# A change to a kernel

A Trainium2 kernel in raw Bass. Each change is traced through the code before it is run; then its result is given, and at the end why.

## The inputs

From the reference program:

~~~python
D_MODEL = 1024
BATCH = 1
SEQ = 256
DEPTH = 2
CTX_LEN = 256
GRID_W = 64
N_EVEN = (DEPTH + 1) // 2
N_ODD = DEPTH // 2
EPS = 1e-6
MLA_HEADS = 8
QK_NOPE = 64
QK_ROPE = 32
QK_HEAD = QK_NOPE + QK_ROPE
V_HEAD = 64
Q_LORA = 384
KV_LORA = 256
ROPE_BASE = 10000.0
Q_BLOCK = 128
FNET_GROUPS = 4
FNET_GROUP_W = 128
FNET_W = FNET_GROUPS * FNET_GROUP_W
CONF_GROUPS = 4
CONF_W = 512
CONF_WIDTH = 31
SC_W = 512
SC_WIDTH = 3
D_FF = -(-8 * D_MODEL // (3 * 256)) * 256
EVEN_KV_END = Q_LORA + KV_LORA + QK_ROPE
EVEN_IN = EVEN_KV_END + FNET_W
EVEN_MIX = MLA_HEADS * V_HEAD + FNET_W
ODD_IN = 2 * CONF_W + 3 * SC_W
ODD_MIX = CONF_W + SC_W
DEPTH_2 = 1
N_MIXERS = 2
N_MOD = 6
NORM_EPS = 1e-6
NA_HEADS = 16
NA_HEAD_DIM = D_MODEL // NA_HEADS
NA_WIN_H = 8
NA_WIN_W = 16
HY_FILTER_WIDTH = 64
HY_EMB_DIM = 33
HY_BANDS = (HY_EMB_DIM - 1) // 2
HY_SHORT_WIDTH = 3
HY_DECAY_TARGET = 1e-2
HY_SHORT_DECAY_PCT = 0.3
HY_LONG_DECAY_PCT = 1.5
D_FF_2 = 2816
FFN_CONV_WIDTH = 3
def setup_inputs(seed=0):
    out = dict(first_inputs(seed))
    for name, value in second_inputs(seed + 1).items():
        if name != "x":
            out[name + "_2"] = value
    return out
def setup_inputs(seed=0):
    import zlib
    import numpy as np
    out = dict(_drawn_inputs(seed))
    spreads = {}
    factors = {'ctx': 4.611,
     'a_q_ln_g': 8.0,
     'a_kv_ln_g': 8.0,
     'a_w_uq': 2.678,
     'a_w_uk': 2.957,
     'a_q_norm_g': 8.0,
     'a_k_norm_g': 8.0,
     'b_conf_dw_b': 8.0,
     'b_conf_ln_g': 7.388,
     'b_conf_ln_b': 8.0,
     'l0_norm1_2': 8.0,
     'l0_na_q_gain_2': 8.0,
     'l0_na_k_gain_2': 8.0,
     'l0_na_rpb_2': 8.0,
     'l0_ffn_conv_b_2': 31.669,
     'l0_norm2_2': 8.0}
    for name, (base, spread) in spreads.items():
        noise = np.random.default_rng([zlib.crc32(name.encode()), seed]).standard_normal(out[name].shape)
        drawn = base * np.exp(spread * noise) if base else spread * noise
        out[name] = jnp.asarray(drawn.astype(out[name].dtype))
    for name, factor in factors.items():
        out[name] = (out[name] * factor).astype(out[name].dtype)
    return out
~~~

## The kernel

This version passes the check below. Parts that the changes do not touch are left out, as marked.

~~~python
import math
from contextlib import ExitStack
import numpy as np
import concourse.bass as bass
from concourse import mybir
P = 128
D = 1024
KT = D // P
T = 256
F_FF = 2816
FT = F_FF // P
EPS = 1e-6
LAYERS = 3
MODS = 6 * KT
MLA_H, NOPE, ROPE_D, QK, VH = 8, 64, 32, 96, 64
QL_T, KVL_T, FN_T = 3, 2, 4
CONF_K, SC_K, CG = 31, 3, 4
NA_H, NA_D, GRID_W, WIN = 16, 64, 64, 16
ROWS = T // GRID_W
# ... lines 20 to 25 stand in the diff
LEAD = 4
PROBS = 3
# ... lines 28 to 35 stand in the diff
W_FF0 = W_OUT0 + KT
W_IN1, N_IN1 = W_FF0 + 3 * FT, 20
W_OUT1 = W_IN1 + N_IN1
# ... lines 39 to 53 left out
RAW_STREAM = [g for g in STREAM if g != STREAM[3]]
# ... lines 55 to 58 left out
def sums_before(g):
    return sum(n < g for n in SUM_GROUPS)
# ... lines 61 to 67 left out
def ada_issue_table():
    at = {RING + 2: 18, RING + 3: 20}
    at.update({14: 21, 17: 23, 18: 25, 19: 28, 20: 30, 21: 37, 22: 38, 23: 39, 24: 40, 25: 44})
    for w0, sums, first, cap in ((W_FF0, FF0_SUMS, 40, 92), (W_FF1, FF1_SUMS, 88, 116)):
# ... lines 72 to 87 left out
def columns(sizes):
    out, at = {}, 0
    for name, n in sizes:
        out[name] = (at, at + n)
        at += n
    return out, at
PARAMS, N_PARAMS = columns([
    ("c", LAYERS * KT * 2), ("ada_b", LAYERS * MODS), ("norm1", LAYERS * KT), ("norm2", LAYERS * KT),
    ("q_ln", QL_T), ("kv_ln", KVL_T), ("q_norm", 1), ("k_norm", 1), ("k_nope", 1),
    ("conf_dw", CG * CONF_K), ("conf_b", CG), ("ln_g", CG), ("ln_b", CG), ("sc_dw", CG * SC_K),
# ... lines 98 to 104 stand in the diff
    + [(("qk", i), 8) for i in range(UNITS)])
SQ_ORDER = (0, 1, 5, 2, 3, 4, 6, 7)
STAT_ORDER = ([("norm", 0), ("norm", 1), "kv", ("mq", 0), ("mq", 1), ("mk", 0), ("mk", 1), ("mk", 2), ("mk", 3), ("norm", 5), ("norm", 2), ("norm", 3), ("conf", 0),
               ("conf", 1),
               ("norm", 4), ("norm", 6)] + [("qk", i) for i in range(UNITS)] + [("norm", 7)])
def constant_table():
    t = np.zeros((P, N_CONSTS), np.float32)
    def put(name, a):
        c0, _ = CONSTS[name]
        t[:a.shape[0], c0:c0 + a.shape[1]] = a
    put("ident", np.eye(P))
    put("ones", np.ones((P, 1)))
    row = np.arange(P)[:, None]
# ... lines 118 to 122 left out
    inv = np.float32(10000.0) ** (-np.arange(per_axis, dtype=np.float32) / np.float32(per_axis))
    n = np.arange(T)
    row, col = (n // GRID_W).astype(np.float32), (n % GRID_W).astype(np.float32)
    ang = np.concatenate([row[:, None] * inv, col[:, None] * inv], axis=1).astype(np.float32)
    cos, sin = np.zeros((P, T), np.float32), np.zeros((P, T), np.float32)
    cos[NOPE:QK] = np.concatenate([np.cos(ang), np.cos(ang)], axis=1).T
    sin[QK:] = np.concatenate([-np.sin(ang), np.sin(ang)], axis=1).T
    put("rope", cos + sin)
    by_tile = lambda a: a.reshape(2, P, ROPE_D).transpose(1, 0, 2).reshape(P, 2 * ROPE_D)
    put("q_cos", by_tile(np.concatenate([np.cos(ang), np.cos(ang)], axis=1)))
    put("q_sin", by_tile(np.concatenate([-np.sin(ang), np.sin(ang)], axis=1)))
    c = np.arange(P)
    w = 2 * np.pi * np.outer(c, c) / P
    put("dft_c", np.concatenate([np.cos(w), np.sin(w)], axis=1))
    w = 2 * np.pi * (np.outer(n, n) % T) / T
# ... lines 138 to 147 stand in the diff
    ALU, ACT, AX = mybir.AluOpType, mybir.ActivationFunctionType, mybir.AxisListType
    MUL, ADD, SUB = ALU.mult, ALU.add, ALU.subtract
    ctx = ExitStack()
    with ctx:
        def sb(name, shape, dt=fp):
            return ctx.enter_context(nc.sbuf_tensor(name, shape, dt))
        def sem(name):
            return ctx.enter_context(nc.semaphore(name))
# ... lines 156 to 158 left out
        a_raw = sb("a_raw", [P, AGRP, BLK])
        xT = sb("xT", [P, KT, T])
        h_hi = sb("h_hi", [P, KT, 2 * T + 2], fr)
        h_lo = sb("h_lo", [P, KT, 2 * T + 2], fr)
# ... lines 163 to 166 left out
        gain = sb("gain", [P, KT])
# ... lines 168 to 173 left out
        o_unit = ada_s[:].rearrange("p (b t) -> p b t", b=2)
# ... lines 175 to 177 left out
        tmp = big[:, 4096:6144].rearrange("p (k t) -> p k t", k=KT)
        keysT = big[:, 0:4096].rearrange("p (h t) -> p h t", h=8)
        querT = big[:, 4096:6144].rearrange("p (h t) -> p h t", h=8)
        vals = sb("vals", [P, 4, D])
        work = sb("work", [P, (PROBS + 4) * 512])
        prob = work[:, 0:PROBS * 512].rearrange("p (b t) -> p b t", b=PROBS)
        probT = work[:, PROBS * 512:].rearrange("p (b e k t) -> p b e k t", b=2, e=2, k=4)
        nmax = sb("nmax", [P, 32])
# ... lines 186 to 192 left out
        bank = [ctx.enter_context(nc.psum_tensor(f"bank{i}", [P, 2 * T], fp)) for i in range(8)]
# ... lines 194 to 196 left out
        def cc(name, lo=0, hi=None):
            c0, c1 = CONSTS[name]
            return con[:, c0 + lo:(c1 if hi is None else c0 + hi)]
        ident, ones = cc("ident"), cc("ones")
# ... lines 201 to 210 left out
        q_cos, q_sin = (cc(name).rearrange("p (t d) -> p t d", t=2) for name in ("q_cos", "q_sin"))
# ... lines 212 to 219 left out
        confp = vals[:, 0:2, :].rearrange("p a b -> p (a b)")[:, 0:CG * 288].rearrange("p (g t) -> p g t", g=CG)
        cacc = vals[:, 2, :].rearrange("p (g t) -> p g t", g=CG)
        ccen = vals[:, 3, :].rearrange("p (g t) -> p g t", g=CG)
        tap = work[:, 1536:1536 + TAP_RING * T].rearrange("p (b t) -> p b t", b=TAP_RING)
        csq = work[:, 512:1536].rearrange("p (g t) -> p g t", g=CG)
        h_whole = ([vals[:, 0:2, :].rearrange("p a b -> p (a b)")[:, 1152 + k * T:1152 + (k + 1) * T] for k in range(3)]
                   + [big[:, 3104:3104 + T]] + [tmp[:, k, :] for k in range(4, KT)])
        scp = big[:, 2048:2048 + CG * 264].rearrange("p (g t) -> p g t", g=CG)
        sacc = big[:, 4096:4096 + CG * T].rearrange("p (g t) -> p g t", g=CG)
        bias = sb("bias", [P, BIASES, GRID_W, DRS])
# ... lines 230 to 240 stand in the diff
        taps = sb("taps", [P, 2, 4])
        SCALED = T + 2
        s_hi = [h_hi[:, k, T:T + SCALED] for k in range(KT)]
        s_lo = [h_lo[:, k, T:T + SCALED] for k in range(KT)]
# ... lines 245 to 248 left out
        first_gate, first_up = (vals[:, 1, e * 512:(e + 1) * 512].rearrange("p (b t) -> p b t", b=2) for e in range(2))
# ... lines 250 to 254 left out
        a_loaded = [sem(f"a_loaded{i}") for i in range(AGRP)]
        fourth_loaded = [sem(f"fourth_group_loaded{i}") for i in range(AGRP)]
        hi_done, split_done, w_used = sem("w_hi_done"), sem("w_split_done"), sem("w_used")
        a_used = sem("ada_block_used")
        full = [sem(f"bank{i}_full") for i in range(8)]
# ... lines 260 to 267 left out
        ada_summed, sum_mods = sem("ada_block_summed"), sem("summed_mods_ready")
        ctx_summed = sem("ada_block_summed_for_context")
        krsq_ready, kr_taken, rope_ready = sem("rope_sq"), sem("rope_taken"), sem("rope_ready")
        tmp_ready, hhi_ready, hlo_ready = sem("norm_scaled"), sem("h_hi_ready"), sem("h_lo_ready")
# ... lines 272 to 275 left out
        f1_ready, o_hi, o_lo = sem("dft1_ready"), sem("mix_hi"), sem("mix_lo")
# ... lines 277 to 285 left out
        nmax_ready, exp_ready, rinv_ready, pT_ready, pv_done, o_copied, o_normed = (
            sem("nmax_ready"), sem("exp_ready"), sem("row_sums_inverted"), sem("probT_ready"), sem("pv_done"),
            sem("heads_copied"), sem("heads_normed"))
        sg_ready, conf_ready, cen_ready, csq_ready = (
            sem("sigmoid_ready"), sem("gated"), sem("centred"), sem("centred_sq"))
# ... lines 291 to 297 stand in the diff
        pT_other = sem("probT_ready_by_vector")
        dve_seq, act_seq = sem("dve_step"), sem("act_step")
# ... lines 300 to 305 left out
        tiles, last_taken, made_count = {}, [None] * 8, [0] * 8
# ... lines 307 to 315 left out
            place_tile(("sum", name), b, (root_ready, STAT_ORDER.index(name) + 1))
# ... lines 317 to 319 left out
                place_tile(("inv", n), 2, (inv_copied, 1))
# ... lines 321 to 323 left out
                place_tile(("inv", n), n // 2 + 1, (first_inv, n // 2))
                return
            place_stat(("norm", n), 7)
            place_tile(("inv", n), {1: 4, 6: 6}.get(n, 5), (tmp_ready, KT * (n + 1)))
# ... lines 328 to 330 left out
            place_tile(("columns", g), (3, 4)[n % 2] if n < 4 else 6, (mod_ready, n + 1), (ada_turned, n + 1))
# ... lines 332 to 342 left out
        place_tile(("sum", "ql"), 5, (q_biased, 1))
# ... lines 344 to 349 left out
        place_tile("rope", 2, (k_row_copied, 1))
# ... lines 351 to 371 left out
                place_tile((name, "sc", n), (7, 0, 1, 6)[n % 4], (exp_ready, at0 + n + 1))
# ... lines 373 to 391 left out
                place_tile(("inv", 5), 6, (tmp_ready, KT * 6))
# ... lines 393 to 406 left out
        for half in range(2):
            place_tile(("csum", half), 4, (cen_ready, half + 1))
            place_stat(("conf", half), 5)
            place_tile(("inv", "conf", half), 5, (cn_ready, half + 1))
# ... lines 411 to 435 left out
        def write_tile(pe, name):
            b, _, before = tiles[name]
# ... lines 438 to 452 left out
        NORMS = [("x", T, 0, 0, 0), ("c", 0, 1, 0, 0), ("x", 0, 0, 0, 1), ("x", T, 0, 1, 0),
                 ("x", 0, 0, 1, 1), ("c", T, 1, 2, 0), ("x", 0, 0, 2, 0), ("x", T, 0, 2, 1)]
        UPDATES = [0, 0, 1, 2, 3, 4, 4, 5]
# ... lines 456 to 465 left out
        def _(sp):
# ... lines 467 to 473 left out
            def ada_to(n):
                while ada_next[0] < n:
                    m = ada_next[0]
                    s, g = m % AGRP, STREAM[m // AGRP]
                    if g not in RAW_STREAM:
                        sp.dma_start(vals[:, s, :], ada[AGRP * g + s]).then_inc(fourth_loaded[s], 16)
                    else:
                        at = RAW_STREAM.index(g)
                        old = RAW_STREAM[at - 1] if at else -1
                        if old in ROW_GROUPS:
                            sp.wait_ge(a_used, AGRP * row_place(old) + s + 1)
                        elif old >= 0:
                            sp.wait_ge(ada_summed, AGRP * sums_before(old) + s + 1)
                        if g == 34:
                            sp.wait_ge(bias_used, NA_H)
                        sp.dma_start(a_raw[:, s, :], ada[AGRP * g + s]).then_inc(a_loaded[s], 16)
# ... lines 490 to 510 left out
            for pair in range(KT // 2):
                tiles_of = slice(2 * pair, 2 * pair + 2)
# ... lines 513 to 515 left out
        @block.gpsimd
        def _(pool):
            nc.gpsimd.memset(eps[:], EPS).then_inc(const_ready, 1)
# ... lines 519 to 529 stand in the diff
                    pool.wait_ge(*squared(n, k))
                    nc.gpsimd.tensor_tensor(v[:, 0, :], v[:, 0, :], v[:, k, :], ADD).then_inc(added, 1)
                    pooled[0] += 1
# ... lines 533 to 541 stand in the diff
            pool.wait_ge(lsq_ready, QL_T)
            for k in range(1, QL_T):
                if k > 1:
                    pool.wait_ge(latents_added, k - 1)
                nc.gpsimd.tensor_tensor(q_sq[:, 0:T], q_sq[:, 0:T], q_sq[:, k * T:(k + 1) * T], ADD).then_inc(latents_added, 1)
            pool.wait_ge(lsq_ready, QL_T + KVL_T)
            kv_squares = sq.rearrange("p k t -> p (k t)")
            nc.gpsimd.tensor_tensor(kv_squares[:, 0:2 * T], kv_squares[:, 0:2 * T], kv_squares[:, 2 * T:4 * T], ADD)\
# ... lines 550 to 553 left out
            for m, (g, k) in enumerate(POOL_TAPS):
# ... lines 555 to 559 left out
                first = tap[:, (m - 1) % TAP_RING, :] if k == 1 else cacc[:, g, :]
                nc.gpsimd.tensor_tensor(cacc[:, g, :], first, tap[:, m % TAP_RING, :], ADD).then_inc(pool_taps, 1)
                if k == POOL_K - 1:
                    pool.wait_ge(pool_taps, added_to(m))
                    pool.wait_ge(base_ready, POOL_CONV.index(g) + 1)
                    nc.gpsimd.tensor_tensor(cacc[:, g, :], cacc[:, g, :], ccen[:, g, :], ADD).then_inc(pool_taps, 1)
            add_squares(4)
# ... lines 567 to 589 stand in the diff
            hi_next = [0]
            steps = [0]
            def split_hi(w, s, turn):
# ... lines 593 to 595 left out
                nc.scalar.copy(w_hi[:, s, :], w_raw[:, s, :]).then_inc(hi_done, 1)
# ... lines 597 to 607 left out
            def root(name, width, bias=eps):
                b = wait_tile(act, ("sum", name))
# ... lines 610 to 613 left out
            def ada_copy(g):
# ... lines 615 to 617 left out
                nc.scalar.copy(ada_s[:], b[:, :]).then_inc(ada_copied, 1)
            def cond_copy(n, halves=range(2)):
                for half in halves:
                    b = wait_tile(act, ("cond", n, half))
                    nc.scalar.copy(cond_row[n][:, half * 512:(half + 1) * 512], b[:, :]).then_inc(cond_copied, 1)
            def square(n, k):
                src, upd = NORMS[n][0], UPDATES[n]
# ... lines 625 to 636 left out
            def shift(n, k):
                _, c0, col, layer, which = NORMS[n]
                act.wait_ge(tmp_ready, KT * n + k + 1)
                sh = mods[:, layer, 3 * KT * which + k, col:col + 1]
                nc.scalar.activation(h_hi[:, k, c0:c0 + T], tmp[:, k, :], ACT.Identity, bias=sh).then_inc(hhi_ready, 1)
# ... lines 642 to 644 left out
            def scaled_hi(layer, k):
                act.wait_ge(x_updated, 2 * layer * KT + k + 1)
                if k == 0:
                    act.wait_ge(gain_ready, layer + 1)
                    m0 = 3 * KT
                    nc.scalar.copy(h_hi[:, :, 2 * T:2 * T + 2],
                                   mods[:, layer, m0:m0 + KT, 0:1].broadcast_to([P, KT, 2])).then_inc(s_hi_ready, 1)
                nc.scalar.activation(s_hi[k][:, 0:T], xT[:, k, :], ACT.Copy, scale=gain[:, k:k + 1]).then_inc(s_hi_ready, 1)
# ... lines 653 to 672 left out
            def exponential(name, at0, query_scale, n):
                b = wait_tile(act, (name, "sc", n))
# ... lines 675 to 681 stand in the diff
                    if name == "na" and n % 4 == 3:
                        return
                    b = wait_tile(act, (name, "tr", n))
                    j, e = n // 2, n % 2
                    if j >= 2:
                        act.wait_ge(pv_done, at0 + 2 * (j - 1))
                    nc.scalar.copy(probT[:, j % 2, e, :, :], b[:, :].rearrange("p (k q) -> p k q", k=4))\
                        .then_inc(pT_ready, 1)
                def out_copied(p):
                    b = wait_tile(act, (name, "o", p))
                    if p >= 2:
                        act.wait_ge(o_lo, o0 + p - 1)
# ... lines 694 to 700 stand in the diff
                            exponential(name, at0, query_scale, n)
                        if n >= 2:
                            turned(n - 2)
                    if 1 <= j <= LEAD:
                        split_to(w_next + j - 1)
                    if j >= 4 and j % 2 == 0:
                        out_hi(j // 2 - 2)
                    if j >= 3 and j % 2:
                        out_copied(j // 2 - 1)
                for n in (2 * heads - 2, 2 * heads - 1):
                    turned(n)
                out_hi(heads // 2 - 2)
                out_copied(heads // 2 - 1)
                out_hi(heads // 2 - 1)
            def ffn(layer):
                w0, g0 = (W_FF0, W_FF1, W_FF2)[layer], FT * layer
                split_to(w0 + LEAD - 1)
                def turn(i, splits_on=True, more=True):
# ... lines 719 to 723 left out
                    def activate(s):
                        b = tiles[("up", layer, s)][0]
                        if layer < 2:
                            act.wait_ge(w_used, 6 * i + (w0 + 2 * s + 2))
                            nc.scalar.activation(act_f[:, s, :], bank[b][:, 0:T], ACT.Silu).then_inc(ff_act, 1)
                        else:
                            act.wait_ge(pads_ready, 1)
                            act.wait_ge(up_normed, 4 * i + (2 * s + 1))
                            nc.scalar.activation(gpad[:, s, 1:T + 1], gate_scaled[:, s, :], ACT.Identity,
                                                 bias=shift_cols[:, s:s + 1]).then_inc(ff_pad, 1)
# ... lines 734 to 737 left out
                    def high(s):
                        act.wait_ge(ff_mul, 2 * i + (g0 + s + 3))
                        nc.scalar.copy(g_hi[:, s, :], gate_f[:, s, :]).then_inc(ff_hi, 1)
# ... lines 741 to 760 left out
                    b = wait_tile(act, ("inv", 7))
# ... lines 762 to 774 left out
                    b = wait_tile(act, ("inv", n))
# ... lines 776 to 944 left out
            def tap_products(n):
                for m in range(made[0], made[0] + n):
                    g, k = POOL_TAPS[m]
                    src, wk = confp[:, g, 1 + k:1 + k + T], pc("conf_dw", CONF_K * g + k)
# ... lines 949 to 958 left out
            for j in range(N_IN1):
# ... lines 960 to 972 left out
                elif 8 <= j < 16 and j % 2 == 0:
# ... lines 974 to 976 left out
                    nc.scalar.copy(sgate[:, g % 2, :], b[:, 0:T]).then_inc(scc_ready, 1)
# ... lines 978 to 981 left out
                if j >= 16:
                    g = j - 16
                    act.wait_ge(sc_out, g + 1)
                    nc.scalar.copy(h_hi[:, 4 + g, 0:T], sacc[:, g, :]).then_inc(o_hi, 1)
# ... lines 986 to 990 left out
            for half in range(2):
# ... lines 992 to 995 left out
                for g in (2 * half, 2 * half + 1):
                    act.wait_ge(conf_out, g + 1)
                    nc.scalar.copy(h_hi[:, g, 0:T], cacc[:, g, :]).then_inc(o_hi, 1)
# ... lines 999 to 1010 left out
            def row_root(i):
                c0, c1 = STATS["qk", i]
                act.wait_ge(rows_summed, i + 1)
                nc.scalar.activation(stat[:, c0:c1], stat[:, c0:c1], ACT.Sqrt, bias=(eps if i < 8 else eps_h)[:],
                                     scale=1.0 / NA_D if i < 8 else 1.0).then_inc(root_ready, 1)
# ... lines 1016 to 1021 stand in the diff
            def value_copy(half, t):
                b = wait_tile(act, ("v2", half, t))
                nc.scalar.copy(vals[:, t, half * 512:(half + 1) * 512], b[:, :]).then_inc(v_ready, 1)
# ... lines 1025 to 1045 left out
        def _(dve):
            lo_next = [0]
            seq = [0]
            def step(ins):
                seq[0] += 1
                ins.then_inc(dve_seq, 1)
                dve.wait_ge(dve_seq, seq[0])
# ... lines 1053 to 1062 left out
            def ada_take(g):
                dve.wait_ge(ada_turned, row_place(g) + 1)
                at = PARAMS["ada_b"][0]
                mflat = mods[:].rearrange("p l m c -> p (l m) c")
                dst, b = mflat[:, AGRP * g:AGRP * (g + 1), :], par[:, at + AGRP * g:at + AGRP * (g + 1)]
                bank_of = bank[tiles["columns", g][0]]
# ... lines 1069 to 1084 left out
            def sum_mod_blocks(n):
                for m in range(sums_next[0], sums_next[0] + n):
# ... lines 1087 to 1100 left out
                    nc.vector.scalar_tensor_tensor(
                        out=a_raw[:, s, :], in0=a_raw[:, s, :], scalar=1.0, in1=cond_row[later], op0=MUL, op1=MUL,
                        accum_out=flat_mods[:, AGRP * g + s, 0:1]).then_inc(ada_summed, 1)
# ... lines 1104 to 1110 left out
            def norm_gain(n):
                src, c0, col, layer, which = NORMS[n]
                m0 = 3 * KT * which
# ... lines 1114 to 1129 left out
            def scaled_lo(layer, k):
                if k == 0:
                    dve.wait_ge(s_hi_ready, (KT + 1) * layer + 1)
                    m0 = 3 * KT
                    nc.vector.tensor_tensor(h_lo[:, :, 2 * T:2 * T + 2],
                                            mods[:, layer, m0:m0 + KT, 0:1].broadcast_to([P, KT, 2]),
                                            h_hi[:, :, 2 * T:2 * T + 2].bitcast(fp), SUB).then_inc(s_lo_ready, 1)
                dve.wait_ge(s_hi_ready, (KT + 1) * layer + k + 2)
                nc.vector.scalar_tensor_tensor(out=s_lo[k][:, 0:T], in0=xT[:, k, :], scalar=gain[:, k:k + 1],
                                               in1=s_hi[k][:, 0:T].bitcast(fp), op0=MUL, op1=SUB).then_inc(s_lo_ready, 1)
            def scale(n, k):
                v = ctxT if NORMS[n][0] == "c" else xT
                if n in (2, 4):
                    dve.wait_ge(first_inv, n // 2)
# ... lines 1144 to 1151 stand in the diff
                dve.wait_ge(hhi_ready, KT * n + k + 1)
                nc.vector.scalar_tensor_tensor(
                    out=h_lo[:, k, c0:c0 + T], in0=tmp[:, k, :], scalar=mods[:, layer, m0 + k, col:col + 1],
                    in1=h_hi[:, k, c0:c0 + T].bitcast(fp), op0=ADD, op1=SUB).then_inc(hlo_ready, 1)
# ... lines 1156 to 1165 left out
            def first_gain(k0):
                step(nc.vector.scalar_tensor_tensor(
                    out=gain[:, k0:k0 + 4], in0=mods[:, 0, KT + k0:KT + k0 + 4, 0], scalar=1.0,
                    in1=pc("norm1", k0, 4), op0=ADD, op1=MUL))
            def biased_maxima(n0):
                added_at = {}
# ... lines 1172 to 1193 stand in the diff
                c = STATS["mq", 0][0] + row_of(n)
                nc.vector.tensor_tensor(nmax[:, n:n + 1], nmax[:, n:n + 1], stat[:, c:c + 1], MUL)\
                    .then_inc(nmax_ready, 1)
            def attention(name, heads, at0, o0, w_next):
                def turned(n):
                    b = wait_tile(dve, (name, "tr", n))
                    j, e = n // 2, n % 2
                    if j >= 2:
                        dve.wait_ge(pv_done, at0 + 2 * (j - 1))
                    nc.vector.tensor_copy(probT[:, j % 2, e, :, :], b[:, :].rearrange("p (k q) -> p k q", k=4))\
                        .then_inc(pT_other, 1)
                def row_sums(p):
                    dve.wait_ge(exp_ready, at0 + 4 * (p + 1))
                    nc.vector.reciprocal(rinv[:, 4 * p:4 * (p + 1)], rsum[:, 4 * p:4 * (p + 1)]).then_inc(rinv_ready, 1)
                def out_normed(p):
                    b = wait_tile(dve, (name, "o", p))
                    dve.wait_ge(o_copied, at0 // 4 + p + 1)
                    nc.vector.tensor_tensor(o_unit[:, p % 2, :], o_unit[:, p % 2, :], b[:, T:2 * T], MUL).then_inc(o_normed, 1)
                def out_lo(p):
# ... lines 1213 to 1220 stand in the diff
                    if name == "na" and j >= 2 and j % 2 == 0:
                        turned(2 * j - 1)
                    if name == "na" and j + 1 < heads:
# ... lines 1224 to 1243 left out
            def project_out(layer, w0):
# ... lines 1245 to 1250 left out
                for j in range(KT):
# ... lines 1252 to 1254 left out
                    nc.vector.scalar_tensor_tensor(out=xT[:, j, :], in0=b[:, 0:T],
                                                   scalar=mods[:, layer, 2 * KT + j, 0:1], in1=xT[:, j, :],
                                                   op0=MUL, op1=ADD).then_inc(x_updated, 1)
# ... lines 1258 to 1271 left out
            def ffn(layer):
# ... lines 1273 to 1276 left out
                def turn(i, splits_on=True, more=True):
                    first, final = (isinstance(i, int) and i == n for n in (0, FT // 2 - 1))
# ... lines 1279 to 1290 left out
                    def convolve(s):
                        normed(s, 0)
                        at = PARAMS["ff_conv"][0]
# ... lines 1294 to 1476 left out
            def query_lo(k):
                src = bank[tiles["in0", k][0]][:, 0:T] if k < 2 else q_raw
# ... lines 1479 to 1489 left out
                    b = wait_tile(dve, ("sum", "ql"))
# ... lines 1491 to 1563 left out
            def key_scale(t):
# ... lines 1565 to 1574 left out
                rope = k_row[:, 4 + t * ROPE_D:4 + (t + 1) * ROPE_D].unsqueeze(1).unsqueeze(1).broadcast_to([P, 2, 4, ROPE_D])
# ... lines 1576 to 1580 left out
            b = wait_tile(dve, "rope")
# ... lines 1582 to 1608 left out
            def conv_taps(n):
                for g, k in tap_list[taps_done[0]:taps_done[0] + n]:
                    src = confp[:, g, 1 + k:1 + k + T]
# ... lines 1612 to 1628 left out
            def conv_base(g):
                acc = bank[6][:, 0:T]
                for k in range(POOL_K, CONF_K):
                    src = confp[:, g, 1 + k:1 + k + T]
# ... lines 1633 to 1646 left out
            def short_conv(g):
# ... lines 1648 to 1650 left out
                for k in range(SC_K):
                    src = scp[:, g, k:k + T]
# ... lines 1653 to 1670 left out
            def conf_normed(half):
                g = 2 * half
                inv = wait_tile(dve, ("inv", "conf", half))
# ... lines 1674 to 1766 left out
        def _(pe):
# ... lines 1768 to 1775 left out
            def ada_rows(g, ks=range(KT)):
# ... lines 1777 to 1782 left out
                for k in ks:
                    s, part = k // 2, k % 4
# ... lines 1785 to 1795 left out
                b = write_tile(pe, ("columns", g))
                pe.wait_ge(ada_copied, row_place(g) + 1)
                for m in range(AGRP):
                    ins = nc.tensor.matmul(b[:, 2 * m:2 * m + 2], ada_s[:, m * P:(m + 1) * P], cc("of_cond"),
                                           start=True, stop=True)
# ... lines 1801 to 1803 left out
                b = write_tile(pe, ("sum", name))
# ... lines 1805 to 1824 left out
            def norm_sums(n, part=slice(None)):
                order = sum_order(n)
                b = bank[tiles["sum", ("norm", n)][0]]
                for k in order[part]:
                    if k == order[0]:
                        write_tile(pe, ("sum", ("norm", n)))
# ... lines 1831 to 1884 left out
            def scores(name, rows, j):
                for n in (2 * j, 2 * j + 1):
# ... lines 1887 to 1893 stand in the diff
                    b = write_tile(pe, (name, "tr", n))
                    pe.wait_ge(exp_ready, at0 + n + 1)
                    for kt in range(4):
                        ins = nc.tensor.transpose(b[:, kt * P:(kt + 1) * P], prob[:, n % PROBS, kt * P:(kt + 1) * P],
                                                  ident)
                    ins.then_inc(full_of((name, "tr", n)), 1)
                def weigh(j):
                    p, t = j // 2, j % 2
                    if j == 0:
                        pe.wait_ge(v_ready, values_ready)
# ... lines 1904 to 1914 stand in the diff
                        for n in range(4):
                            e, t = n % 2, n // 2
                            ins = nc.tensor.matmul(b[e * VH:(e + 1) * VH, T + t * P:T + (t + 1) * P],
                                                   rinv[:, 4 * p + n:4 * p + n + 1].broadcast_to([P, VH]), ident,
                                                   start=True, stop=True)
                        ins.then_inc(full_of((name, "o", p)), 1)
                for j in range(begun, 2):
                    scores(name, rows, j)
                for j in range(heads):
                    turn(2 * j)
                    turn(2 * j + 1)
                    if j + 2 < heads:
                        if name == "mla":
                            pe.wait_ge(head_ready, 2 * ((j + 2) // 2) + 2)
                        elif j == 0:
                            pe.wait_ge(head_ready, MLA_H + UNITS)
                        scores(name, rows, j + 2)
                    if j:
                        weigh(j - 1)
                weigh(heads - 1)
# ... lines 1935 to 1969 left out
            def project_out(layer, w0):
                def mixed_ready(k):
                    return (o_lo, 8 * layer + (1 + (k if layer == 2 else (k + 4) % KT)))
                if layer == 1:
                    project_two_branches(w0, mixed_ready)
                    first = 6
                else:
                    order = list(range(KT)) if layer == 2 else [4, 5, 6, 7, 0, 1, 2, 3]
                    first = 2 if layer == 2 else 4
# ... lines 1979 to 2139 left out
                    ins = nc.tensor.matmul(b[:, t * T:(t + 1) * T], fu[:, g, t * P:(t + 1) * P], cc("dft_c"),
                                           start=True, stop=True)
# ... lines 2142 to 2166 left out
            def latent_products(name, w):
                split_ready(w)
                pe.wait_ge(llo_ready, QL_T + KVL_T)
                for t in range(4):
                    b = write_tile(pe, (name, t))
                    for k in range(KVL_T):
                        at = (2 * k + t // 2, T + (t % 2) * P)
# ... lines 2174 to 2178 left out
                b = write_tile(pe, "rope")
                pe.wait_ge(krsq_ready, 1)
                for t in range(4):
                    nc.tensor.matmul(b[:, t:t + 1], kr_sq[:, t * P:(t + 1) * P], cc("of_rope", 0, 1), start=True, stop=True)
# ... lines 2183 to 2259 left out
            def qkv_block(w, ts, part, release=True, after=None):
                split_ready(w)
                for e in range(2):
# ... lines 2263 to 2266 left out
                    for n, (name, t) in enumerate(ts):
                        if k == 0:
                            write_tile(pe, name)
                        at = slice((t + 2) % 4 * P, ((t + 2) % 4 + 1) * P)
# ... lines 2271 to 2305 left out
            def head_rows(h):
                rows = slice((h % 2) * NA_D, (h % 2 + 1) * NA_D)
                return querT[rows, h // 2, :], keysT[rows, h // 2, :]
            for s in range(20, N_QKV):
                if s >= 22:
                    pe.wait_ge(head_ready, MLA_H + 10)
# ... lines 2312 to 2318 stand in the diff
    w = np.zeros((N_W, P, BLK), np.float32)
    def across(at, m, tiles=None):
        n = m.shape[1] // P
        w[at:at + n] = m.reshape(KT, P, n, P).transpose(2, 1, 0, 3).reshape(n, P, BLK)
    def ffn(at, w1, w3, w2):
        b = w[at:at + 3 * FT].reshape(FT // 2, 6, P, BLK)
# ... lines 2325 to 2329 left out
        if at == W_FF2:
            n = np.arange(3 * FT).reshape(FT // 2, 6)
            order = [n[0, :5]] + [np.r_[n[t, 0:2], n[t - 1, 5], n[t, 2:5]] for t in range(1, FT // 2)] + [n[-1, 5:]]
# ... lines 2333 to 2344 left out
        return np.stack([u.reshape(D, 4, P), v.reshape(D, 4, P)], axis=2).reshape(D, 8 * P)
    across(W_IN1, np.concatenate([woven(gate, a), woven(scc, sx), sb_], axis=1))
# ... lines 2347 to 2359 left out
    sums = m.reshape(LAYERS, D, MODS // AGRP, AGRP, P).transpose(0, 2, 3, 4, 1).reshape(N_A // AGRP, AGRP, P, BLK)
# ... lines 2361 to 2364 left out
def pack_params(i):
    t = np.zeros((P, N_PARAMS), np.float32)
    def put(name, a):
        c0, c1 = PARAMS[name]
        assert a.shape[1] == c1 - c0, name
        t[:a.shape[0], c0:c1] = a
# ... lines 2371 to 2384 left out
    put("k_nope", np.tile(i["a_k_norm_g"][0][:NOPE], 2)[:, None])
# ... lines 2386 to 2390 left out
    put("na_q", np.tile(i["l0_na_q_gain_2"], 2)[:, None])
    put("na_k", np.tile(i["l0_na_k_gain_2"], 2)[:, None])
# ... lines 2393 to 2417 left out
~~~

## The check

Each version is built for the chip and then run in the instruction-level simulator with its race detector on. The run must end, and the outputs must be finite and agree with the reference within bounds. A version can fail by a data race, a semaphore race, a deadlock, NaN or inf, wrong values, a read of memory that it has not written, or a refusal by the build. The simulator fills memory that was never written with NaN and refuses most reads of bytes that still belong to an earlier tile.

## Change 1, to the kernel above

~~~diff
--- before.py
+++ after.py
@@ -20,6 +20,8 @@
 TOEP = 2 * GRID_W - 1
 DRS = 2 * ROWS - 1
 MASKED = -1e30
+NEAR = GRID_W // 2 + WIN // 2
+RAW_COLS = NEAR + WIN // 2
 BLK = KT * P
 RING = 6
 AGRP = 4
@@ -28,8 +30,9 @@
 POOL_CONV = (0, 2)
 TAP_RING = 8
 BIASES = 4
-IN_ADA = 9
-BIAS_HOMES = BIASES + IN_ADA
+RAW_EARLY, RAW_LATE = 2, 6
+HOMES_EARLY, HOMES_LATE = 3, 6
+BIAS_HOMES = HOMES_EARLY + HOMES_LATE
 W_IN0, N_IN0 = 0, 10
 W_UQ, N_UQ = 10, 3
 W_UK, W_UV, W_OUT0 = 13, 14, 15
@@ -98,7 +101,7 @@
     ("na_q", 1), ("na_k", 1), ("q_gain", 1), ("k_gain", 1), ("ff_conv", FT * 4)])
 N_SELECT = 142
 CONSTS, N_CONSTS = columns([
-    ("ident", P), ("ones", 1), ("of_pair", 2), ("of_rope", MLA_H), ("of_query", 1), ("of_cond", 2), ("rope", T), ("dft_c", 2 * P), ("dft_n", 2 * 2 * T), ("mask", GRID_W), ("q_cos", 2 * ROPE_D), ("q_sin", 2 * ROPE_D)])
+    ("ident", P), ("ones", 1), ("of_pair", 2), ("of_rope", MLA_H), ("of_query", 1), ("of_cond", 2), ("rope", T), ("dft_c", 2 * P), ("dft_n", 2 * 2 * T), ("mask", 2 * NEAR), ("q_cos", 2 * ROPE_D), ("q_sin", 2 * ROPE_D)])
 STATS, N_STAT = columns(
     [(("norm", n), 2) for n in range(8)] + [("kv", 4), ("ql", 2)]
     + [(("mq", t), MLA_H) for t in range(2)] + [(("mk", t), MLA_H) for t in range(4)] + [ (("conf", 0), CG), (("conf", 1), CG)]
@@ -138,10 +141,13 @@
     norm = 1.0 / math.sqrt(T * P)
     both = np.stack([np.cos(w) * norm, -np.sin(w) * norm])
     put("dft_n", both.reshape(2, 2, P, T).transpose(2, 0, 1, 3).reshape(P, 4 * T))
-    q = np.arange(P) % GRID_W
-    k = np.arange(GRID_W)
-    first = np.clip(q - WIN // 2, 0, GRID_W - WIN)[:, None]
-    put("mask", np.where((k >= first) & (k < first + WIN), 0.0, MASKED))
+    masks = []
+    for half in range(2):
+        q = GRID_W - 1 - (np.arange(P) // ROWS + GRID_W // 2 * half)
+        k = GRID_W - 1 - (np.arange(NEAR) + (GRID_W - NEAR) * half)
+        first = np.clip(q - WIN // 2, 0, GRID_W - WIN)[:, None]
+        masks.append(np.where((k >= first) & (k < first + WIN), 0.0, MASKED))
+    put("mask", np.concatenate(masks, axis=1))
     return t
 def program(nc, weights, ada, xt_in, ctx1_in, ctx2_in, params_in, consts_in, rpb_in, out_t):
     fp, fr = mybir.dt.float32, mybir.dt.float32r
@@ -230,11 +236,27 @@
         cond_row = [bias[:].rearrange("p b c d -> p (b c d)")[:, 0:D], cc("dft_n")]
         ctx_row, pair_out = work[:, 1024:2048], work[:, 2048:3072]
         cond_row.append(ctx_row)
-        in_ada = a_raw[:].rearrange("p s b -> p (s b)")[:, 0:IN_ADA * GRID_W * DRS]\
-            .rearrange("p (h c d) -> p h c d", h=IN_ADA, c=GRID_W)
-        def bias_of(h):
-            s = h % BIAS_HOMES
-            return bias[:, s] if s < BIASES else in_ada[:, s - BIASES]
+        flat_bias, flat_ada = bias[:].rearrange("p b c d -> p (b c d)"), a_raw[:].rearrange("p s b -> p (s b)")
+        def raw_slot(h):
+            return h % RAW_EARLY if h < HOMES_EARLY else RAW_EARLY + (h - HOMES_EARLY) % RAW_LATE
+        def raw_loads(h):
+            return sum(raw_slot(g) == raw_slot(h) for g in range(h + 1))
+        def raw_of(h):
+            n = raw_slot(h)
+            v, at = (flat_bias, n) if n < RAW_EARLY else (flat_ada, n - RAW_EARLY)
+            return v[:, at * RAW_COLS * DRS:(at + 1) * RAW_COLS * DRS]
+        def bias_of(h, t):
+            n = h % BIAS_HOMES
+            v, at = ((flat_bias, RAW_EARLY * RAW_COLS * DRS + n * 2 * NEAR * ROWS) if n < HOMES_EARLY else
+                     (flat_ada, RAW_LATE * RAW_COLS * DRS + (n - HOMES_EARLY) * 2 * NEAR * ROWS))
+            return v[:, at + t * NEAR * ROWS:at + (t + 1) * NEAR * ROWS]
+        def key_span(name, n):
+            if name == "mla":
+                return slice(0, 2 * T)
+            return slice(0, 3 * P + (NEAR - GRID_W // 2) * ROWS) if n // 2 % 2 == 0 else \
+                slice(P - (NEAR - GRID_W // 2) * ROWS, 4 * P)
+        by_rows = lambda a: a.rearrange("p (r c) -> p r c", r=ROWS)
+        by_cols = lambda a: a.rearrange("p (c r) -> p r c", r=ROWS)
         nsq = work[:, 0:1024].rearrange("p (b t) -> p b t", b=2)
         rows_of = work[:, 1024:3072].rearrange("p (b t) -> p b t", b=4)
         gpad = vals[:, 0, 0:2 * (T + 2)].rearrange("p (b t) -> p b t", b=2)
@@ -291,7 +313,7 @@
         whole_ready = sem("h_whole_ready")
         conv_done, base_ready = sem("conv_group_done"), sem("conv_base_ready")
         cn_ready, conf_out, scc_ready, sc_out = sem("conf_normed"), sem("conf_silu"), sem("scc_ready"), sem("short_out")
-        b_loaded = [sem(f"bias_loaded{i}") for i in range(BIAS_HOMES)]
+        b_loaded = [sem(f"bias_loaded{i}") for i in range(RAW_EARLY + RAW_LATE)]
         bias_ready, bias_used = sem("bias_masked"), sem("bias_used")
         ff_act, ff_mul, ff_hi, ff_lo = sem("ff_activated"), sem("ff_product"), sem("ff_hi"), sem("ff_lo")
         ff_pad, ff_cv = sem("ff_padded"), sem("ff_convolved")
@@ -519,11 +541,12 @@
             nc.gpsimd.memset(eps_q[:], QK * EPS).then_inc(const_ready, 1)
             nc.gpsimd.memset(eps_h[:], NA_D * EPS).then_inc(const_ready, 1)
             def load_bias(h):
-                if h >= BIAS_HOMES:
-                    pool.wait_ge(bias_used, h - (BIAS_HOMES - 1))
-                src = bass.AP(rpb_in.tensor, h * TOEP * DRS + (GRID_W - 1) * DRS,
-                              [[1, 2], [-DRS, GRID_W], [1, GRID_W * DRS]])
-                pool.dma_start(bias_of(h).rearrange("p c d -> p (c d)"), src).then_inc(b_loaded[h % BIAS_HOMES], 16)
+                if raw_loads(h) > 1:
+                    before = max(g for g in range(h) if raw_slot(g) == raw_slot(h))
+                    pool.wait_ge(bias_ready, 2 * (before + 1))
+                src = bass.AP(rpb_in.tensor, h * TOEP * DRS + (GRID_W - NEAR) * DRS,
+                              [[DRS, GRID_W // 2], [1, ROWS], [1, RAW_COLS * DRS]])
+                pool.dma_start(raw_of(h), src).then_inc(b_loaded[raw_slot(h)], 16)
             def add_squares(n):
                 v = sq_of(n)
                 for k in range(1, POOLED[n]):
@@ -533,9 +556,16 @@
                     if k + 1 < POOLED[n]:
                         pool.wait_ge(added, pooled[0])
             def mask_bias(h):
-                pool.wait_ge(b_loaded[h % BIAS_HOMES], 16 * (h // BIAS_HOMES + 1))
-                nc.gpsimd.tensor_tensor(bias_of(h), bias_of(h), cc("mask").unsqueeze(2).broadcast_to([P, GRID_W, DRS]),
-                                        ADD).then_inc(bias_ready, 1)
+                pool.wait_ge(b_loaded[raw_slot(h)], 16 * raw_loads(h))
+                if h >= BIAS_HOMES:
+                    pool.wait_ge(bias_used, h - (BIAS_HOMES - 1))
+                for t in range(2):
+                    c0 = WIN // 2 * t
+                    nc.gpsimd.tensor_tensor(
+                        bias_of(h, t).rearrange("p (c r) -> p c r", r=ROWS),
+                        raw_of(h).rearrange("p (c d) -> p c d", d=DRS)[:, c0:c0 + NEAR, 0:ROWS][:, ::-1, ::-1],
+                        cc("mask", t * NEAR, (t + 1) * NEAR).unsqueeze(2).broadcast_to([P, NEAR, ROWS]), ADD)\
+                        .then_inc(bias_ready, 1)
             pooled = [0]
             add_squares(0)
             add_squares(1)
@@ -567,23 +597,23 @@
             add_squares(6)
             pool.wait_ge(s_tab, 16)
             pool.wait_ge(ada_summed, AGRP * sums_before(24))
-            for h in range(BIASES):
+            for h in range(RAW_EARLY):
                 load_bias(h)
-            for h in range(BIASES):
+            mask_bias(0)
+            load_bias(2)
+            mask_bias(1)
+            mask_bias(2)
+            pool.wait_ge(ada_summed, AGRP * sums_before(34))
+            for h in range(HOMES_EARLY, HOMES_EARLY + RAW_LATE):
+                load_bias(h)
+            for h in range(HOMES_EARLY, NA_H):
                 mask_bias(h)
-            pool.wait_ge(ada_summed, AGRP * sums_before(34))
-            for h in range(BIASES, BIAS_HOMES):
-                load_bias(h)
-            for h in range(BIASES, BIAS_HOMES):
-                mask_bias(h)
-            for h in range(BIAS_HOMES, NA_H):
-                load_bias(h)
-            for h in range(BIAS_HOMES, NA_H):
-                mask_bias(h)
+                if h + RAW_LATE < NA_H:
+                    load_bias(h + RAW_LATE)
             for p in range(NA_H // 2 - 1):
                 pool.wait_ge(o_hi, 16 + p + 1)
-                nc.gpsimd.tensor_tensor(h_lo[:, p, 0:T], o_unit[:, p % 2, :], h_hi[:, p, 0:T].bitcast(fp), SUB)\
-                    .then_inc(o_lo, 1)
+                nc.gpsimd.tensor_tensor(by_rows(h_lo[:, p, 0:T]), by_cols(o_unit[:, p % 2, :])[:, :, ::-1],
+                                        by_rows(h_hi[:, p, 0:T].bitcast(fp)), SUB).then_inc(o_lo, 1)
             add_squares(7)
         @block.scalar
         def _(act):
@@ -675,7 +705,8 @@
                 act.wait_ge(nmax_ready, at0 + n + 1)
                 if n >= PROBS:
                     act.wait_ge(full_of((name, "tr", n - PROBS)), tiles[name, "tr", n - PROBS][1][1])
-                nc.scalar.activation(prob[:, n % PROBS, :], b[:, :], ACT.Exp, bias=nmax[:, n:n + 1],
+                at = key_span(name, n)
+                nc.scalar.activation(prob[:, n % PROBS, at], b[:, at], ACT.Exp, bias=nmax[:, n:n + 1],
                                      scale=query_scale(n), accum_out=rsum[:, n:n + 1]).then_inc(exp_ready, 1)
             def attention(name, heads, at0, o0, query_scale, w_next, begun=0):
                 def turned(n):
@@ -694,7 +725,10 @@
                     nc.scalar.copy(o_unit[:, p % 2, :], b[:, 0:T]).then_inc(o_copied, 1)
                 def out_hi(p):
                     act.wait_ge(o_normed, at0 // 4 + p + 1)
-                    nc.scalar.copy(h_hi[:, p, 0:T], o_unit[:, p % 2, :]).then_inc(o_hi, 1)
+                    if name == "na":
+                        nc.scalar.copy(by_rows(h_hi[:, p, 0:T]), by_cols(o_unit[:, p % 2, :])[:, :, ::-1]).then_inc(o_hi, 1)
+                    else:
+                        nc.scalar.copy(h_hi[:, p, 0:T], o_unit[:, p % 2, :]).then_inc(o_hi, 1)
                 for j in range(heads):
                     for n in (2 * j, 2 * j + 1):
                         if n >= begun:
@@ -1016,6 +1050,8 @@
             def head_copy(i):
                 b = wait_tile(act, ("qt", i))
                 half, t = (i // 4, i % 4) if i < 8 else ((i - 8) // 2, i % 2)
+                if i < 8:
+                    t = (1, 2, 0, 3)[t]
                 dst = (keysT if i < 8 else querT)[:, 4 * half:4 * half + 4, t * P:(t + 1) * P]
                 nc.scalar.activation(dst, b[:, :].rearrange("p (f t) -> p f t", f=4), ACT.Copy,
                                      scale=pc("na_k" if i < 8 else "na_q")).then_inc(head_ready, 1)
@@ -1144,8 +1180,12 @@
                     inv = first_inv_row
                 else:
                     inv = wait_tile(dve, ("inv", n))[:, 0:T]
-                nc.vector.scalar_tensor_tensor(out=tmp[:, k, :], in0=v[:, k, :], scalar=gain[:, k:k + 1],
-                                               in1=inv, op0=MUL, op1=MUL).then_inc(tmp_ready, 1)
+                if n == 6:
+                    out, v, inv = by_cols(tmp[:, k, :]), by_rows(v[:, k, :])[:, :, ::-1], by_rows(inv)[:, :, ::-1]
+                else:
+                    out, v = tmp[:, k, :], v[:, k, :]
+                nc.vector.scalar_tensor_tensor(out=out, in0=v, scalar=gain[:, k:k + 1], in1=inv, op0=MUL, op1=MUL)\
+                    .then_inc(tmp_ready, 1)
             def shift_low(n, k):
                 src, c0, col, layer, which = NORMS[n]
                 m0 = 3 * KT * which
@@ -1172,22 +1212,20 @@
                 for n in (n0, n0 + 1):
                     b = wait_tile(dve, ("na", "sc", n))
                     h, t = 2 * (n // 4) + n % 2, n // 2 % 2
-                    if t == 0:
-                        dve.wait_ge(bias_ready, h + 1)
-                    m0 = 3 + 2 * t
-                    nc.vector.tensor_tensor(
-                        b[:, T:2 * T].rearrange("p (r c) -> p r c", r=ROWS),
-                        b[:, T:2 * T].rearrange("p (r c) -> p r c", r=ROWS),
-                        bias_of(h)[:, :, m0 - ROWS + 1:m0 + 1][:, :, ::-1].rearrange("p c r -> p r c"), ADD)\
-                        .then_inc(dve_seq, 1)
-                    seq[0] += 1
+                    dve.wait_ge(bias_ready, 2 * h + t + 1)
+                    at = key_span("na", n)
+                    near = bias_of(h, t)
+                    first = P - at.start
+                    for local, part in ((b[:, at.start:P], near[:, 0:first]), (b[:, 3 * P:at.stop], near[:, first:])):
+                        nc.vector.tensor_tensor(local, local, part, ADD).then_inc(dve_seq, 1)
+                        seq[0] += 1
                     added_at[n] = seq[0]
                 for n in (n0, n0 + 1):
                     dve.wait_ge(dve_seq, added_at[n])
                     if n // 2 % 2 == 1:
                         dve.sem_inc(bias_used, 1)
-                    nc.vector.tensor_reduce(nmax[:, n:n + 1], bank[tiles["na", "sc", n][0]][:, :], AX.X, ALU.max, negate=True)\
-                        .then_inc(nmax_ready, 1)
+                    nc.vector.tensor_reduce(nmax[:, n:n + 1], bank[tiles["na", "sc", n][0]][:, key_span("na", n)], AX.X,
+                                            ALU.max, negate=True).then_inc(nmax_ready, 1)
             def maximum(name, n):
                 b = wait_tile(dve, (name, "sc", n))
                 step(nc.vector.tensor_reduce(nmax[:, n:n + 1], b[:, :], AX.X, ALU.max, negate=True))
@@ -1213,8 +1251,12 @@
                     dve.wait_ge(o_hi, o0 + p + 1)
                     if name == "na":
                         dve.wait_ge(o_lo, o0 + p)
-                    nc.vector.tensor_tensor(h_lo[:, p, 0:T], o_unit[:, p % 2, :], h_hi[:, p, 0:T].bitcast(fp), SUB)\
-                        .then_inc(o_lo, 1)
+                    if name == "na":
+                        nc.vector.tensor_tensor(by_rows(h_lo[:, p, 0:T]), by_cols(o_unit[:, p % 2, :])[:, :, ::-1],
+                                                by_rows(h_hi[:, p, 0:T].bitcast(fp)), SUB).then_inc(o_lo, 1)
+                    else:
+                        nc.vector.tensor_tensor(h_lo[:, p, 0:T], o_unit[:, p % 2, :], h_hi[:, p, 0:T].bitcast(fp), SUB)\
+                            .then_inc(o_lo, 1)
                 if name == "na":
                     biased_maxima(0)
                 for j in range(heads):
@@ -1887,7 +1929,8 @@
                     b = write_tile(pe, (name, "sc", n))
                     q, k = rows(2 * (j // 2) + n % 2)
                     t = j % 2
-                    nc.tensor.matmul(b[:, :], q[:, t * P:(t + 1) * P], k, start=True, stop=True)\
+                    at = key_span(name, n)
+                    nc.tensor.matmul(b[:, at], q[:, t * P:(t + 1) * P], k[:, at], start=True, stop=True)\
                         .then_inc(full_of((name, "sc", n)), 1)
             def attention(name, heads, at0, rows, values, values_ready, begun):
                 def turn(n):
@@ -1904,11 +1947,15 @@
                     pe.wait_ge(*turned_by(name, at0, 2 * j))
                     pe.wait_ge(*turned_by(name, at0, 2 * j + 1))
                     b = write_tile(pe, (name, "o", p)) if t == 0 else bank[tiles[(name, "o", p)][0]]
-                    for kt in range(4):
+                    at = key_span(name, 2 * j)
+                    order = range(4) if name == "mla" else (0, 3, 1, 2) if t == 0 else (1, 0, 2, 3)
+                    for kt in order:
+                        keys = slice(max(at.start - kt * P, 0), min(at.stop - kt * P, P))
                         for e in range(2):
-                            ins = nc.tensor.matmul(b[e * VH:(e + 1) * VH, t * P:(t + 1) * P], values(2 * p + e, kt),
-                                                   probT[:, j % 2, e, kt, :], start=(kt == 0), stop=(kt == 3))
-                            if kt == 3:
+                            ins = nc.tensor.matmul(b[e * VH:(e + 1) * VH, t * P:(t + 1) * P],
+                                                   values(2 * p + e, kt)[keys], probT[keys, j % 2, e, kt, :],
+                                                   start=(kt == order[0]), stop=(kt == order[-1]))
+                            if kt == order[-1]:
                                 ins.then_inc(pv_done, 1)
                     if t == 1:
                         pe.wait_ge(rinv_ready, at0 // 4 + p + 1)
@@ -2312,7 +2359,7 @@
                     scores("na", head_rows, s - 22)
                 qkv_block(W_QKV + s, [(("v2", 1, t), t) for t in range(4)], s - 20)
                 turn_rows(s)
-            attention("na", NA_H, 16, head_rows, lambda h, kt: vals[:, kt, h * NA_D:(h + 1) * NA_D], 12, 2)
+            attention("na", NA_H, 16, head_rows, lambda h, kt: vals[:, (2, 0, 1, 3)[kt], h * NA_D:(h + 1) * NA_D], 12, 2)
             project_out(2, W_OUT2)
             ffn(2)
 def pack_weights(i):
~~~

### Trace

1. The hunks in order.
- Constants: `NEAR` = 32+8 = 40, `RAW_COLS` = 48; 2+6 raw slots, 3+6 bias homes, `BIAS_HOMES` = 9.
- `CONSTS`: `mask` goes from 64 to 80 columns, 64 bytes per partition.
- `constant_table`: two masks, in reversed-column order.
- Views: `raw_of` and `bias_of(h, t)` over `bias` and `a_raw`; also `key_span`, `by_rows`, `by_cols`.
- `b_loaded`: 13 semaphores become 8.
- Pool: `load_bias`, `mask_bias`, their order, and `o_lo`.
- ACT: `exponential` over a span, `out_hi` reordered, `head_copy` puts key tiles at (1,2,0,3).
- DVE: `scale` for n = 6, `biased_maxima`, `out_lo`.
- PE: scores over a span, `weigh` with partial partitions, values in order (2,0,1,3).

2. Token order. For n = 6 the output is `by_cols(tmp)` and the inputs are `by_rows(...)[:, :, ::-1]`, so tmp[4c+r] = x[64r+63-c] times the inverse taken at the same source token. All three views are [P,4,64]. NORMS[6] is the local stream of layer 2. On the way out, `by_rows(h_hi)` at (r,c) takes o_unit[(63-c)*4+r], the exact inverse. `out_hi`, Pool's `o_lo` and DVE's `out_lo` all use that form, so high and low parts match and the residual in `xT` keeps its order.

3. Key order. `at = slice((t + 2) % 4 * P, ...)` makes row tiles 0,1 the context and 2,3 the local tokens. `(1, 2, 0, 3)[t]` places local0 at 0:128, context at 128:384, local1 at 384:512. Values by position are then tiles 2,0,1,3, and `(2, 0, 1, 3)[kt]` is that list.

4. Do the spans hold every allowed key? Query tile 0 has reversed columns 0..31, columns 63..32. Column 32 has window 24..39, reversed 24..39, inside 0..39. The span is 0:416, which is local0, context and 8 columns of local1. Tile 1 begins at column 31, window 23..38, reversed 25..40, inside 24..63; its span is 96:512. n//2%2 equals j%2, so all users agree on the tile. Dropped keys were masked with -1e30 and added nothing to `rsum`.

5. Does the bias index agree? The old load put table column 63+kc-qc and row index 3+qr-kr at each score. The new DMA gives partition 4qi+r the column 24+qi+c and row d+r. In tile 0, 63+qi-k needs c = 39-k, and `0:40` reversed gives it. In tile 1, 71+qi-k needs c = 47-k, and `8:48` reversed gives it. `0:ROWS` reversed is d = 3-kr. The last element read is 55*7+3+335 = 723, below 889. The mask uses q = 63-(p//4+32t) and k = 63-(i+24t), the same axes. The adds take `near[0:128]`, `near[128:160]` for tile 0 and `near[0:32]`, `near[32:160]` for tile 1, at scores 0:128, 384:416, 96:128 and 384:512. All widths match.

6. Space in the homes. `flat_bias` has 4*64*7 = 1792 floats: 672 raw plus 3*320 = 960 is 1632. `flat_ada` has 4096: 2016+1920 = 3936. Raw and home areas are disjoint.

7. Raw slots by hand. Heads 0,1,2 use slots 0,1,0; 3..8 use 2..7; 9..14 use 2..7; 15 uses 2. `load_bias(2)` waits `bias_ready` >= 2, both halves of head 0, already issued. `mask_bias(2)` waits for 32 on slot 0. `load_bias(9)` follows `mask_bias(3)` and waits for 8, which is head 3's second half. The last, `load_bias(15)` after `mask_bias(9)`, waits for 20. A slot never has two DMAs in flight, so each multiple of 16 means landed data, as the Trainium skill (DMA: Bandwidth & Descriptors) requires.

8. Homes reused. Head 9 overwrites home 0 after `bias_used` >= 1; head 15 overwrites home 6 after >= 7. `dve.sem_inc(bias_used, 1)` follows a wait on both adds of the second query tile. DVE waits `2 * h + t + 1`, the order in which Pool increments. Group 34's load into `a_raw` still waits for 16, and raw reads precede `bias_ready`, hence that count.

9. Can the smaller pool deadlock? Pool cannot start `o_lo` until `mask_bias(15)`, needing `bias_used` 7, given at n = 14. DVE reaches n = 14 through the look-ahead guarded by `j + 1 < heads`, at j = 6 by the pattern. ACT first needs Pool's output in `out_copied(2)` at j = 7, after `exponential(14)` and `exponential(15)`. So no cycle forms in the printed lines. The loop body after that guard is left out.

10. Head 3 now needs `ada_summed` through `sums_before(34)`, where formerly head 4 was first. DVE would need it about two turns sooner. Where those sums are issued is left out; nothing printed puts them inside attention.

11. Unwritten reads. ACT writes `prob[:, n % PROBS, at]` only, yet PE transposes all 512 columns. The earlier `mla` attention writes all 512 columns of each of the three slots, so no byte is unwritten, and the later `nsq` and `rows_of` in the same place hold finite numbers. Their writers had to precede the old full-width exponential, behind the same waits, and PE follows `exp_ready`. The stale rows reach `probT` but `probT[keys, ...]` skips them.

12. `weigh`. Tile 0 runs kt 0,3,1,2 with 128,32,128,128 rows; tile 1 runs 1,0,2,3 with the 32 rows at partition 96. Both operands start at 0 or 96, positions that the Trainium skill (TensorE: Matmul & The Clock Gate) lists. Do different row tiles collide in a bank? The two 32-row matmuls of e = 0 and 1 share a row tile and write different quadrants; their neighbours use all rows and so cannot run beside them. The first matmul has `start` and covers the whole output of its e, with quadrants 0-1 and 2-3 separate. `pv_done` still rises twice per j. For `mla`, `range(4)` and full slices leave the old loop.

13. Operand legality. Each DVE add has one PSUM input and one SBUF input, both fp32; Pool touches SBUF alone. In `scale` only `inv` is from PSUM. Reversed views were already used for the old bias add. Score columns outside the span are never read: both the maximum and the exponential use `key_span`.

14. Nothing certain was found. The riskiest new access is PE's transpose of stale `prob` columns, closed by the `mla` pass having written them and by `values(2 * p + e, kt)[keys]` leaving them out of the product. What remains open is the unseen timing of the sums before group 34. The forecast is a pass.

Verdict before the run: it passes the check (chance of passing: 83 in 100).

### Result

The version failed with a data race.

~~~text
PsumBankConflict: PSUM bank conflict (core 0): PE WRITE(bank4) and the earlier PE WRITE(bank4) both use PSUM bank 4, partitions 0-31, and nothing orders them: the earlier instruction is PE instruction #5144 and engine PE is only synchronized with PE instructions through #5139. PSUM collision: two Tensor Engine matmuls from different row tiles (stationary operands at SBUF partitions 0 and 96, tiling mode 32x64) write the same PSUM bank quadrant (partitions 0-63 and 0-63) without ordering. The PE array runs different row tiles of one tiling mode concurrently; on trn2 this is NRT error 1004 (PSUM_COLLISION) at 4 or more fp32 columns per matmul and silently wrong sums at 1-2 columns.
Prior Instruction I-10245 :  PE Matmult out=[dt.float32@bank4_set:[[512, 64], [1, 128]]] in=[dt.float32@work_set+1920:[[3584, 32], [1, 128]], dt.float32@vals_set+3072:[[4096, 32], [1, 64]]] start_tensor_calc=False stop_tensor_calc=False tile_size=(32, 64) tile_position=(0, 0) 
Current Instruction I-10271 :  PE Matmult out=[dt.float32@bank4_set+128:[[512, 64], [1, 128]]] in=[dt.float32@work_set+346624:[[3584, 32], [1, 128]], dt.float32@vals_set+395264:[[4096, 32], [1, 64]]] start_tensor_calc=False stop_tensor_calc=False tile_size=(32, 64) tile_position=(96, 0) 
~~~

## Trying a fix

The message sets two PE matmuls on bank 4, partitions 0-63, against each other: the prior one, #5144, from SBUF partition 0 at column 0, the current one from 96 at column 128, both in mode 32x64. In `weigh` these are kt 3 of t = 0 and kt 0 of t = 1, which share the bank of `(name, "o", p)`. `keys` made them 32-row tiles. Step 12 looked only at neighbours within one j. `write_tile` runs only for t = 0, and the `turned_by` waits concern transposes issued before `weigh(j - 1)`, so PE is synchronized only through #5139. The repair can make t = 1 wait for completion of t = 0. `pv_done` rises twice per j, after the short matmuls, so `at0 + 2 * j` covers it. Only `weigh` has the cut.

~~~diff
--- before.py
+++ after.py
@@ -1948,4 +1948,6 @@
                     pe.wait_ge(*turned_by(name, at0, 2 * j + 1))
                     b = write_tile(pe, (name, "o", p)) if t == 0 else bank[tiles[(name, "o", p)][0]]
+                    if name == "na" and t == 1:
+                        pe.wait_ge(pv_done, at0 + 2 * j)
                     at = key_span(name, 2 * j)
                     order = range(4) if name == "mla" else (0, 3, 1, 2) if t == 0 else (1, 0, 2, 3)
~~~

Before `weigh(j)`, PE has issued exactly `at0 + 2 * j` increments of `pv_done`, with `at0` = 16 after the eight `mla` heads, so the wait ends once the earlier j is complete and cannot deadlock. Both e halves are covered, and later increments follow the wait. Between different p, a reused bank is likely guarded by `write_tile`. The remaining risk is a fault later in the layer that this stop hid, such as the smaller bias pool. Chance of passing: 85 in 100.

The patched version passed the check.

The run confirms that ordering t = 1 behind t = 0 clears the race, and the check found no second fault; the patched version was not run on a chip. The patch cures the fault and keeps the change. It orders slightly more than the pair needs: the full-row matmuls of kt = 1, first in the odd order, also wait. That `write_tile` guards a reused bank was a guess at left-out lines. The printed code shows no further place to mend.

## Why change 1 failed

The rule that decides the case is in the Trainium skill on PSUM: different row tiles must not write one bank at the same time, and software must order them. Disjoint columns do not help.

Formerly each kt of `weigh` used all 128 rows, hence one row tile, and queue order was enough.

The run does not show whether a chip would collide here, because full-row matmuls lie between the pair.

The trace in hindsight. Step 12 went wrong. It asked the right question, then compared only the two matmuls of one `weigh` call ("The two 32-row matmuls of e = 0 and 1 share a row tile"). The rest was closed by "their neighbours use all rows and so cannot run beside them", with no wait named that orders the pair.

It had itself listed tile 0's 32 rows and tile 1's at 96. The line `b = write_tile(pe, (name, "o", p)) if t == 0 else bank[tiles[(name, "o", p)][0]]` shows that the two calls share a bank. Listing PE's printed waits between them (`turned_by`, and `exp_ready` in `turn`) would have shown none on the earlier product's `pv_done`. The waits inside `write_tile`, which also runs between the two calls, are left out; the message shows that they did not order the pair either.

The timing left open in steps 9 and 10 was not the fault: the patched version adds only a wait on PE, and it passed.

To carry over. When a change trims the contraction rows of matmuls, list every pair of different row tiles of one tiling mode that writes one PSUM bank and quadrant, across successive calls too, and find the wait or explicit drain that orders each pair. Full-row matmuls issued between them did not count as that order for the checker.
